# A change to a kernel

A Trainium2 kernel in Tile. Each change is traced through the code before it is run; then its result is given, and at the end why.

## The inputs

From the reference program:

~~~python
D_MODEL = 1024
BATCH = 1
SEQ = 512
DEPTH = 1
PLE_DIM = 256
MIX_WIDTH = D_MODEL
ATTN_WIDTH = MIX_WIDTH // 2
SGU_WIDTH = MIX_WIDTH - ATTN_WIDTH
HEAD_DIM = 64
N_ATTN_HEADS = ATTN_WIDTH // HEAD_DIM
N_SGU_GROUPS = 4
SGU_GROUP_DIM = SGU_WIDTH // N_SGU_GROUPS
SGU_CHUNK = 128
DILATION_PAIRS = ((128, 1), (512, 4), (2048, 16))
QBLK = 128
D_FF = ((8 * D_MODEL + 3 * 256 - 1) // (3 * 256)) * 256
PROJ_COLS = 3 * ATTN_WIDTH + 2 * SGU_WIDTH
EPS = 1e-6
NEG = -1e30
DEPTH_2 = 2
N_MIXERS = 2
N_A_LAYERS = (DEPTH_2 + 1) // 2
N_B_LAYERS = DEPTH_2 // 2
Q_BLOCK = 128
SB_HEADS = 16
SB_HEAD_DIM = D_MODEL // SB_HEADS
DSA_HEADS = 16
DSA_LATENT = 128
DSA_V_DIM = D_MODEL // DSA_HEADS
IDX_HEADS = 8
IDX_DIM = 64
TOPK_MAX = 256
DSA_IN = DSA_HEADS * DSA_LATENT + DSA_LATENT + IDX_HEADS * IDX_DIM + IDX_DIM + IDX_HEADS
NUM_BUCKETS = 32
MAX_DISTANCE = 128
FFN_DIM = 2816
CONV_W = 3
RMS_EPS = 1e-6
NEG_2 = -1e30
_drawn_inputs = setup_inputs
def setup_inputs(seed=0):
    out = dict(first_inputs(seed))
    for name, value in second_inputs(seed + 1).items():
        if name != "x":
            out[name + "_2"] = value
    return out
def setup_inputs(seed=0):
    import zlib
    import numpy as np
    out = dict(_drawn_inputs(seed))
    spreads = {}
    factors = {'sgu_ln_g': 3.478,
     'sgu_ln_b': 6.822,
     'b_pe_gate': 8.0,
     'ada_b_2': 6.372,
     'norm_mix_2': 6.356,
     'norm_ffn_2': 4.896,
     'dsa_q_norm_2': 8.0,
     'dsa_k_norm_2': 8.0,
     'rel_bias_2': 5.067,
     'ffn_conv_b_2': 8.0}
    for name, (base, spread) in spreads.items():
        noise = np.random.default_rng([zlib.crc32(name.encode()), seed]).standard_normal(out[name].shape)
        drawn = base * np.exp(spread * noise) if base else spread * noise
        out[name] = __import__('jax').numpy.asarray(drawn.astype(out[name].dtype))
    for name, factor in factors.items():
        out[name] = (out[name] * factor).astype(out[name].dtype)
    return out
~~~

## The kernel

This version passes the check below. Parts that the changes do not touch are left out, as marked.

~~~python
import math
from contextlib import ExitStack
import concourse.bass as bass
import concourse.tile as tile
from concourse import mybir
F32 = mybir.dt.float32
F32R = mybir.dt.float32r
BF16 = mybir.dt.bfloat16
AF = mybir.ActivationFunctionType
ALU = mybir.AluOpType
PSUM = bass.MemoryType.PSUM
P = 128
S = 512
NB = S // P
D = 1024
KD = D // P
DFF = 2816
KF = DFF // P
EPS = 1e-6
NEG = -1e30
SENT = -3.0e38
TOPK = 128
AH, SBH, DH, IH = 8, 16, 16, 8
UNIT = 1024
BANKS = {"mm": 3, "sc": 2, "po": 1}
COLS = {}
# ... lines 27 to 36 left out
NCOLS = _n
def t5_buckets():
    out = []
    for n in range(S):
        if n < 16:
            out.append(n)
        else:
            v = 16 + int(math.log(n / 16) / math.log(128 / 16) * 16)
            out.append(min(v, 31))
    return out
class K:
    def __init__(self, tc, a, stop=99):
        self.tc, self.nc, self.a, self.stop = tc, tc.nc, a, stop
        self.n = 0
        self.turn = 0
    def t(self, pool, shape, dt=F32, tag="t", bufs=None):
        self.n += 1
        return pool.tile(list(shape), dt, name=f"{tag}_{self.n}", tag=tag, bufs=bufs)
    def unit(self, src, widths=(512, 512), eng=None):
        nc = self.nc
        n = sum(widths)
        raw = self.t(self.wp, [P, UNIT], F32, "raw", bufs=4)
        nc.sync.dma_start(raw[:, :n], src[:, :n])
        out, c = [], 0
        for w in widths:
            hi = self.t(self.wp, [P, 512], F32R, "whi", bufs=7)
            lo = self.t(self.wp, [P, 512], F32R, "wlo", bufs=7)
            nc.scalar.copy(hi[:, :w], raw[:, c:c + w])
            (eng or nc.vector).tensor_sub(lo[:, :w], raw[:, c:c + w], hi[:, :w].bitcast(F32))
            out.append((hi, lo))
            c += w
        return out
    def mm3(self, out, wh, wl, xh, xl, start, stop):
        mm = self.nc.tensor.matmul
        mm(out, wl, xh, start=start, stop=False)
        mm(out, wh, xh, start=False, stop=False)
        mm(out, wh, xl, start=False, stop=stop)
    def units(self, srcs):
        nc = self.nc
        raws, out = [], [[] for _ in srcs]
        for src in srcs:
            raws.append(self.t(self.wp, [P, UNIT], F32, "raw", bufs=4))
            nc.sync.dma_start(raws[-1], src)
        for j in range(2):
            for raw, o in zip(raws, out):
                hi = self.t(self.wp, [P, 512], F32R, "whi", bufs=7)
                lo = self.t(self.wp, [P, 512], F32R, "wlo", bufs=7)
                part = raw[:, j * 512:(j + 1) * 512]
                nc.scalar.copy(hi, part)
                nc.vector.tensor_sub(lo, part, hi.bitcast(F32))
                o.append((hi, lo))
        return out
    def slabs(self, pss, parts, xs, m=P, per=4, first=True, last=True):
        for k, (xh, xl) in enumerate(xs):
            s = slice(k % per * m, k % per * m + m)
            for ps, w in zip(pss, parts):
                hi, lo = w[k // per]
                self.mm3(ps, hi[:, s], lo[:, s], xh, xl, first and k == 0, last and k == len(xs) - 1)
    def tokmajor(self, pss, srcs, xs):
        w = []
        for k in range(KD):
            xh, xl = xs(k) if callable(xs) else xs[k]
            if k % 2 == 0:
                w = self.unit(srcs[k // 2])
            hi, lo = w[k % 2]
            for tb in range(NB):
                ts = slice(tb * P, (tb + 1) * P)
                self.mm3(pss[tb], xh[:, ts], xl[:, ts], hi, lo, k == 0, k == KD - 1)
    def bank(self, tag):
        return self.t(self.pp, [P, S], F32, tag, bufs=BANKS[tag])
    def any_ps(self):
        self.turn = (self.turn + 1) % 5
        return self.bank("sc" if self.turn > 2 else "mm")
    def mm_ps(self):
        return self.bank("mm")
    def sc_ps(self):
        return self.bank("sc")
    def tr_ps(self):
        return self.t(self.pp, [P, 2, S], F32, "tt", bufs=1)[:, 0, :]
    def four(self):
        return [self.bank("mm"), self.bank("mm"), self.bank("mm"), self.bank("po")]
    def add_square(self, acc, src, pool=None, tag="acc", eng=None):
        if acc is None:
            return self.square(src, self.t(pool or self.sp, [P, S], F32, tag, bufs=1))
        (eng or self.nc.gpsimd).tensor_add(acc, acc, self.square(src))
        return acc
    def square(self, src, out=None):
        sq = self.t(self.sp, [P, S], F32, "sq", bufs=2) if out is None else out
        self.nc.scalar.activation(sq, src, AF.Square)
        return sq
# ... lines 127 to 142 left out
    def stats(self, src, ones, out=None, bcast=True):
        nc = self.nc
        pc = self.tr_ps()
        for tb in range(NB):
            nc.tensor.matmul(pc[:, tb:tb + 1], src[:, tb * P:(tb + 1) * P], ones[:, 0:1], start=True, stop=True)
        ms = self.t(self.sp, [P, NB], F32, "ms", bufs=2)
        nc.vector.tensor_scalar(ms, pc[:, :NB], EPS, None, op0=ALU.add)
        rc = self.t(self.sp, [P, NB], F32, "rc", bufs=3)
        nc.gpsimd.tensor_tensor(rc, ms, self.mhalf[:, :NB], op=ALU.pow)
        if not bcast:
            return rc, None
        pb = self.tr_ps()
        for tb in range(NB):
            nc.tensor.matmul(pb[:, tb * P:(tb + 1) * P], rc[:, tb:tb + 1].to_broadcast([P, P]),
                             self.ident, start=True, stop=True)
        if out == "psum":
            return rc, pb
        if out == "bc":
            R = self.t(self.cp, [P, D], F32, "bc", bufs=1)[:, :S]
            nc.vector.tensor_copy(R, pb)
            return rc, R
        R = self.t(self.sp, [P, S], F32, "R", bufs=1) if out is None else out
        nc.vector.tensor_copy(R, pb)
        return rc, R
    def split(self, src, i, kind="h", pool=None):
        pool = pool or self.xp
        hi = self.t(pool, [P, S], F32R, f"{kind}h{i}", bufs=1)
        lo = self.t(pool, [P, S], F32R, f"{kind}l{i}", bufs=1)
        self.nc.scalar.copy(hi, src)
        self.nc.vector.tensor_sub(lo, src, hi.bitcast(F32))
        return hi, lo
    def split_scaled(self, src, col, i, kind="h", pool=None):
        pool = pool or self.xp
        hi = self.t(pool, [P, S], F32R, f"{kind}h{i}", bufs=1)
        lo = self.t(pool, [P, S], F32R, f"{kind}l{i}", bufs=1)
        self.nc.scalar.activation(hi, src, AF.Copy, scale=col)
        self.nc.vector.scalar_tensor_tensor(lo, src, col, hi.bitcast(F32), op0=ALU.mult, op1=ALU.subtract)
        return hi, lo
    def col(self, name, i=0):
        c = COLS[name] + i
        return self.consts[:, c:c + 1]
    def build(self):
        tc, nc, a = self.tc, self.nc, self.a
        with ExitStack() as ctx:
            cp = ctx.enter_context(tc.tile_pool(name="const", bufs=1))
            self.wp = ctx.enter_context(tc.tile_pool(name="w", bufs=1))
            self.xp = ctx.enter_context(tc.tile_pool(name="x", bufs=1))
            self.sp = ctx.enter_context(tc.tile_pool(name="small", bufs=1))
            self.dp = ctx.enter_context(tc.tile_pool(name="dram", bufs=1, space=bass.MemoryType.DRAM))
            self.pp = ctx.enter_context(tc.tile_pool(name="banks", bufs=1, space=PSUM))
            self.cp = cp
            X = [self.t(self.xp, [P, S], F32, f"X{k}") for k in range(KD)]
# ... lines 195 to 199 left out
            nc.gpsimd.affine_select(self.ident, self.ident, pattern=[[-1, P]], compare_op=ALU.not_equal,
                                    fill=1.0, base=0, channel_multiplier=1)
            self.ones1k = self.t(cp, [P, 1], F32, "ones1k")
            nc.vector.memset(self.ones1k, 1.0 / D)
            self.ones512 = self.t(cp, [P, 1], F32, "ones512")
            nc.vector.memset(self.ones512, 1.0 / 512)
            self.ones128 = self.t(cp, [P, 1], F32, "ones128")
            nc.vector.memset(self.ones128, 1.0 / 128)
# ... lines 208 to 214 left out
            self.c_row = self.dp.tile([1, D], F32, name="c_row", tag="c_row")
# ... lines 216 to 220 left out
            X, M, R = self.mixer_a(X)
# ... lines 222 to 239 left out
    def dump(self, X):
        for k in range(KD):
            self.nc.sync.dma_start(self.a["out"][:, k], X[k])
    def mixer_a(self, X):
        tc, nc, a = self.tc, self.nc, self.a
        xs = []
        def take(k):
            if k:
                nc.sync.dma_start(X[k], a["x"][:, k])
            xs.append(self.split_scaled(X[k], self.col("ln_pre_mix", k), k))
            return xs[k]
        with ExitStack() as ctx:
            mp = ctx.enter_context(tc.tile_pool(name="mixa", bufs=1))
            gctx = ctx.enter_context(ExitStack())
            pm2 = gctx.enter_context(tc.tile_pool(name="gate", bufs=1))
# ... lines 255 to 258 left out
            for k in range(KD):
                acc = self.add_square(acc, X[k])
            rc0, R0 = self.stats(acc, self.ones1k)
            pv = self.four()
            self.tokmajor(pv, [w0[8 + i] for i in range(4)], xs)
            V = []
# ... lines 265 to 269 left out
            nc.scalar.dma_start(wmT, a["wsT"])
            nc.gpsimd.affine_select(wmT, wmT, pattern=[[0, 4], [1, P]], compare_op=ALU.is_ge, fill=0.0,
                                    base=0, channel_multiplier=-1)
            bsr = self.t(pm2, [1, 512], F32, "bsr")
            nc.scalar.dma_start(bsr, a["b_spatial"])
            onesr = self.t(pm2, [1, P], F32, "onesr")
            nc.vector.memset(onesr, 1.0)
            lnb = self.t(pm2, [P, P], F32, "lnb")
            nc.scalar.dma_start(lnb, a["sgu_ln_b"].to_broadcast([P, P]))
            zt, mv = [], self.t(pm2, [P, 16, 2], F32, "mv")
            for tb in range(NB):
                z = self.t(pm2, [P, 512], F32, f"z{tb}")
                nc.scalar.activation(z, pz[tb], AF.Gelu_apprx_tanh, scale=rc0[:, tb:tb + 1])
                for g in range(4):
                    st = self.t(pm2, [P, 6], F32, "bnst", bufs=4)
                    nc.vector.bn_stats(st, z[:, g * P:(g + 1) * P])
                    nc.vector.bn_aggr(mv[:, tb * 4 + g, :], st)
                zt.append(z)
            lnr = self.t(pm2, [P, 16], F32, "lnr")
            nc.vector.tensor_scalar(lnr, mv[:, :, 1], EPS, None, op0=ALU.add)
            lnr2 = self.rsqrt(lnr, "lnr2", 1, pool=pm2)
            pr = self.sc_ps()
            for g in range(4):
                gs = slice(g * P, (g + 1) * P)
                nc.tensor.matmul(pr[:, gs], lnb, wmT[:, g, :], start=True, stop=False)
                nc.tensor.matmul(pr[:, gs], onesr, bsr[:, gs], start=False, stop=True)
            RB = self.t(pm2, [P, 4, P], F32, "RB")
            nc.scalar.copy(RB, pr.rearrange("p (g i) -> p g i", g=4))
            for tb in range(NB):
                for g in range(4):
                    gs, c = slice(g * P, (g + 1) * P), tb * 4 + g
                    nc.vector.tensor_scalar(zt[tb][:, gs], zt[tb][:, gs], mv[:, c, 0:1], lnr2[:, c:c + 1],
                                            op0=ALU.subtract, op1=ALU.mult)
            sacc, ms = None, [None] * 8
            for g in range(4):
                pu = self.mm_ps()
                self.slabs([pu], [self.unit(w0[4 + g])], xs)
                u = self.t(pm2, [P, S], F32, "u", bufs=2)
                nc.vector.tensor_mul(u, pu, R0)
                nc.scalar.activation(u, u, AF.Gelu_apprx_tanh)
                pmx = self.sc_ps()
                for tb in range(NB):
                    nc.tensor.matmul(pmx[:, tb * P:(tb + 1) * P], zt[tb][:, g * P:(g + 1) * P], wmT[:, g, :],
                                     start=True, stop=True)
                m = self.t(pm2, [P, S], F32, "m", bufs=2)
                nc.vector.scalar_tensor_tensor(m.rearrange("p (b i) -> p b i", b=NB),
                                               pmx.rearrange("p (b i) -> p b i", b=NB), self.col("sgu_ln_g"),
                                               RB[:, g:g + 1, :].to_broadcast([P, NB, P]), op0=ALU.mult, op1=ALU.add)
                nc.vector.tensor_mul(u, u, m)
                ms[4 + g] = self.split_scaled(u, self.col("sgu_out_norm", g), 4 + g, "m", mp)
                sacc = self.add_square(sacc, u, mp, "sacc")
            dist, base = self.dilated_bias(pm2, mp)
            gctx.close()
            at = ctx.enter_context(tc.tile_pool(name="atta", bufs=1))
            qz = self.padded(at)
            self.rel_bias(at)
            aacc, ks = [None], {}
            def project(i, j):
                ps = self.mm_ps()
                self.slabs([ps], [self.unit(w0[12 + 2 * i + j])], xs)
                if j == 0:
                    for h in range(2):
                        hs = slice(h * 64, h * 64 + 64)
                        nc.vector.scalar_tensor_tensor(qz[i % 2][hs, h, :], ps[hs], -0.125, R0[hs], op0=ALU.mult, op1=ALU.mult)
                else:
                    ks[i] = self.t(at, [P, S], F32, "k", bufs=2)
                    nc.vector.tensor_mul(ks[i], ps, R0)
            def weights(h):
                A = []
                Bt = self.t(at, [P, S], F32, "Bt", bufs=2)
                nc.vector.scalar_tensor_tensor(Bt, dist, 2.0 ** (-8.0 * (h + 1.0) / AH), base, op0=ALU.mult, op1=ALU.add)
                for qb in range(NB):
                    L = (qb + 1) * P
                    ps = self.sc_ps()
                    nc.tensor.matmul(ps[:, :L], qz[h // 2 % 2][:, h % 2, qb * P:(qb + 1) * P], ks[h // 2][:, :L], start=True, stop=True)
                    sb = self.t(at, [P, S], F32, "sb", bufs=2)
                    nm = self.t(at, [P, 1], F32, "nm", bufs=3)
                    nc.vector.tensor_tensor_reduce(sb[:, :L], ps[:, :L], Bt[:, S - L:], scale=1.0,
                                                   scalar=3.0e38, op0=ALU.add, op1=ALU.min, accum_out=nm)
                    A.append(self.softmax(at, sb, nm, L, -1.0))
                return A
            def apply(i, A):
                o = self.av(at, A, lambda kb, h: V[kb][:, (2 * i + h) * 64:(2 * i + h + 1) * 64], nc.scalar.copy)
                ms[i] = self.split_scaled(o, self.col("attn_out_norm", i), i, "m", mp)
                aacc[0] = self.add_square(aacc[0], o)
            todo = [(i, j) for i in range(4) for j in range(2)]
            for _ in range(4):
                project(*todo.pop(0))
            self.attend(AH // 2, weights, apply, lambda h: todo and project(*todo.pop(0)))
            aacc = aacc[0]
            Rs = self.t(mp, [P, S], F32, "Rs")
            self.stats(sacc, self.ones512, out=Rs)
            M, macc = [], None
            for n in range(8):
                ps = self.mm_ps()
                self.slabs([ps], [self.unit(a["w_out"][n][:, 512:], (512,))], ms[4:])
                m = self.t(self.xp, [P, S], F32, f"hh{n}", bufs=1)
                nc.vector.tensor_mul(m, ps, Rs)
                M.append(m)
            Ra = self.t(mp, [P, S], F32, "Rs")
            self.stats(aacc, self.ones512, out=Ra)
            for n in range(8):
                ps = self.mm_ps()
                self.slabs([ps], [self.unit(a["w_out"][n][:, :512], (512,))], ms[:4])
                m = self.t(at, [P, S], F32, "sb", bufs=2)
                nc.vector.tensor_mul(m, ps, Ra)
                nc.vector.tensor_add(M[n], M[n], m)
                macc = self.add_square(macc, M[n], eng=nc.vector if n == 7 else None)
                if n:
                    nc.scalar.mul(M[n - 1], M[n - 1], self.col("ln_post_mix", n - 1))
            nc.scalar.mul(M[7], M[7], self.col("ln_post_mix", 7))
        _, R = self.stats(macc, self.ones1k, out="bc")
        return X, M, R
    def attend(self, pairs, weights, apply, fill):
        A = [weights(0), weights(1)]
        for i in range(pairs):
            nxt = [weights(2 * i + 2), weights(2 * i + 3)] if i + 1 < pairs else None
            apply(i, A)
            A = nxt
            fill(2 * i)
            fill(2 * i + 1)
    def padded(self, pool):
        out = []
        for b in range(2):
            q = self.t(pool, [P, 2, S], F32, f"qz{b}")
            self.nc.gpsimd.memset(q[64:, 0, :], 0.0)
            self.nc.gpsimd.memset(q[:64, 1, :], 0.0)
            out.append(q)
        return out
    def post(self, X, M, R, k):
        self.nc.vector.tensor_mul(M[k], M[k], R)
        self.nc.vector.tensor_add(X[k], X[k], M[k])
    def dilated_bias(self, pool, keep):
        nc = self.nc
        dist = self.t(keep, [P, S], F32, "dist")
        nc.gpsimd.iota(dist, pattern=[[-1, S]], base=S - P, channel_multiplier=1, allow_small_or_imprecise_dtypes=True)
        cnt = self.t(pool, [P, S], F32, "cnt")
        nc.vector.memset(cnt, 0.0)
        nc.vector.tensor_scalar(cnt, dist, 128.0, None, op0=ALU.is_le)
        for r in (4, 16):
            eq = self.t(pool, [P, S], F32, "eq", bufs=1)
            di = self.t(pool, [P, S], mybir.dt.int32, "di", bufs=1)
            nc.gpsimd.iota(di, pattern=[[-1, S]], base=S, channel_multiplier=1)
            nc.vector.tensor_single_scalar(di, di, r - 1, op=ALU.bitwise_and)
            nc.vector.tensor_copy(eq, di)
            nc.vector.tensor_scalar(eq, eq, 0.0, None, op0=ALU.is_equal)
            nc.vector.tensor_add(cnt, cnt, eq)
        base = self.t(keep, [P, S], F32, "lbase")
        t2 = self.t(pool, [P, S], F32, "lt2")
        nc.vector.tensor_scalar(base, cnt, 0.0, 1e30, op0=ALU.is_equal, op1=ALU.mult)
        for c in (2, 3):
            nc.vector.tensor_scalar(t2, cnt, float(c), -math.log(c), op0=ALU.is_equal, op1=ALU.mult)
            nc.vector.tensor_add(base, base, t2)
        nc.gpsimd.affine_select(base, base, pattern=[[-1, S]], compare_op=ALU.is_ge, fill=1e30,
                                base=S - P, channel_multiplier=1)
        return dist, base
    def softmax(self, pool, sb, nm, L, sign):
        nc = self.nc
        e = self.t(pool, [P, L], F32, f"A{L}", bufs=4)
        den = self.t(pool, [P, 1], F32, "den", bufs=3)
        nc.scalar.activation(e, sb[:, :L], AF.Exp, bias=nm, scale=sign, accum_out=den)
        rd = self.t(pool, [P, 1], F32, "rd", bufs=2)
        nc.vector.reciprocal(rd, den)
        nc.vector.tensor_scalar(e, e, rd, None, op0=ALU.mult)
        return e
    def av(self, pool, A, V, copy):
        nc = self.nc
        out = self.bank("po")
        for kb in range(NB):
            n = S - kb * P
            pt = self.t(self.pp, [P, 2, S], F32, "tt", bufs=1)
            for h in range(2):
                for qb in range(kb, NB):
                    nc.tensor.transpose(pt[:, h, (qb - kb) * P:(qb - kb + 1) * P], A[h][qb][:, kb * P:(kb + 1) * P], self.ident)
            at = self.t(pool, [P, 2, S], F32, "AT", bufs=2)
            copy(at[:, :, :n], pt[:, :, :n])
            for h in range(2):
                nc.tensor.matmul(out[h * 64:h * 64 + 64, kb * P:], V(kb, h), at[:, h, :n], start=kb == 0, stop=kb == NB - 1)
        return out
    def ffn_a(self, X, M, R):
        tc, nc, a = self.tc, self.nc, self.a
        acc, xs = None, []
        with tc.tile_pool(name="ffn", bufs=1) as fp:
            ps = self.four()
            w = self.units([a["w_gate_up"][i] for i in range(4)])
            for k in range(KD):
                self.post(X, M, R, k)
                xs.append(self.split_scaled(X[k], self.col("ln_pre_ffn", k), k))
            self.slabs(ps, w, xs)
            for k in range(KD):
                acc = self.add_square(acc, X[k])
            _, R = self.stats(acc, self.ones1k)
            self.ada = self.ada_steps(0)
            hs = []
            for n in range(KF):
                if n > 1:
                    for j in range(2):
                        ps.append(self.any_ps())
                        self.slabs(ps[-1:], [self.unit(a["w_gate_up"][2 * n + j])], xs)
                        self.step()
                pg, pu = ps[:2]
                ps = ps[2:]
                g = self.t(fp, [P, S], F32, "g", bufs=2)
                nc.vector.tensor_mul(g, pg, R)
                nc.scalar.activation(g, g, AF.Silu)
                u = self.t(fp, [P, S], F32, "u", bufs=2)
                nc.vector.tensor_mul(u, pu, R)
                nc.gpsimd.tensor_mul(g, g, u)
                hs.append(self.split(g, n, "H", fp))
            es = []
            for k in range(2):
                e = self.t(self.sp, [P, S], F32, "sq", bufs=2)
                nc.scalar.dma_start(e, a["p"][:, k])
                hi = self.t(fp, [P, S], F32R, "g", bufs=2)
                lo = self.t(fp, [P, S], F32R, "u", bufs=2)
                nc.scalar.copy(hi, e)
                nc.vector.tensor_sub(lo, e, hi.bitcast(F32))
                es.append((hi, lo))
            M, macc = [], None
            for n in range(8):
                ps = self.down(a["w_down"][n], hs)
                m = self.t(self.xp, [P, S], F32, f"hh{n}", bufs=1)
                nc.scalar.copy(m, ps)
                M.append(m)
                macc = self.add_square(macc, m, eng=nc.vector if n == 7 else None)
                nc.scalar.mul(m, m, self.col("ln_post_ffn", n))
                self.step(2)
            _, R = self.stats(macc, self.ones1k, out="psum")
            E = []
            for n in range(8):
                if n % 4 == 0:
                    w = self.unit(a["w_pe_proj"][n // 4], (512, 512))
                ps = self.bank("sc" if n % 2 else "mm")
                hi, lo = w[n % 4 // 2]
                c = n % 2 * 256
                self.slabs([ps], [[(hi[:, c:], lo[:, c:])]], es)
                e = self.t(fp, [P, S], F32, f"Hh{n}", bufs=1)
                nc.scalar.copy(e, ps)
                E.append(e)
            ps = self.four()
            w = self.units([a["w_pe_gate"][i] for i in range(4)])
            xs = []
            for k in range(KD):
                self.post(X, M, R, k)
                xs.append(self.split(X[k], 8 + k, "H", fp))
            if self.stop == 2:
                return "stop"
            self.begin()
            for n in range(8):
                if n == 0:
                    self.slabs(ps, w, xs)
                elif n > 3:
                    ps = [self.mm_ps()]
                    self.slabs(ps, [self.unit(a["w_pe_gate"][n])], xs)
                g = self.t(fp, [P, S], F32, "g", bufs=2)
                nc.scalar.activation(g, ps.pop(0), AF.Sigmoid, bias=self.col("b_pe_gate", n))
                nc.vector.tensor_mul(g, g, E[n])
                nc.vector.tensor_add(X[n], X[n], g)
                self.finish(X, n, 0)
                self.step()
    def down(self, src, hs):
        ps = self.any_ps()
        w = self.unit(src[:, :1024]) + self.unit(src[:, 1024:2048]) + self.unit(src[:, 2048:], (512, 256))
        self.slabs([ps], [w], hs)
        return ps
    def broadcast_row(self, src):
        cb = self.t(self.cp, [P, D], F32, "bc", bufs=1)
        self.nc.sync.dma_start(cb, src)
        return cb
    def step(self, n=1):
        for _ in range(n):
            next(self.ada, None)
    def dots(self, jobs):
        nc, raw = self.nc, None
        for i, (src, row, out) in enumerate(jobs):
            raw = self.t(self.wp, [P, D], F32, "ada", bufs=1)
            nc.sync.dma_start(raw, src)
            yield
            nc.vector.tensor_tensor_reduce(raw, raw, row, scale=1.0, scalar=0.0, op0=ALU.mult, op1=ALU.add, accum_out=out)
    def ada_steps(self, l):
        nc, a = self.nc, self.a
# ... lines 551 to 555 left out
        for j, norm in enumerate(("norm_mix", "norm_ffn")):
            c = COLS[f"{norm}{l}"]
            nc.vector.scalar_tensor_tensor(self.A[2 * l + j], mod[:, 24 * j + 8:24 * j + 16], 1.0, self.consts[:, c:c + KD],
                                           op0=ALU.add, op1=ALU.mult)
        pt = self.tr_ps()
        nc.tensor.transpose(pt[:48, :P], mod, self.ident)
        rows = self.t(self.sp, [P, S], F32, "sq", bufs=2)[:48, :P]
        nc.scalar.copy(rows, pt[:48, :P])
        flat = self.dp.tile([48, P], F32, name=f"mods{l}", tag=f"mods{l}")
        nc.sync.dma_start(flat, rows)
# ... lines 566 to 569 left out
    def begin(self):
        self.acc, self.xd = None, []
    def finish(self, X, n, b):
        self.xd.append(self.split_scaled(X[n], self.A[b][:, n:n + 1], n))
        self.acc = self.add_square(self.acc, X[n])
    def residual(self, X, n, ps, l, gate, b):
        self.nc.vector.scalar_tensor_tensor(X[n], ps, self.mod[l][:, gate * 8 + n:gate * 8 + n + 1], X[n],
                                            op0=ALU.mult, op1=ALU.add)
        if b < 4:
            self.finish(X, n, b)
        else:
            self.nc.sync.dma_start(self.a["out"][:, n], X[n])
    def enter(self, X, b, ws):
        nc = self.nc
        pss = [self.bank("mm"), self.bank("mm"), self.bank("sc"), self.bank("po")]
        _, R = self.stats(self.acc, self.ones1k)
        self.slabs(pss, self.units(ws), self.xd)
        def slab(i, out=None):
            u = self.t(self.sp, [P, S], F32, "sq", bufs=2) if out is None else out
            nc.vector.tensor_mul(u, pss[i], R)
            nc.scalar.activation(u, u, AF.Identity, bias=self.bsh[b][:, i:i + 1])
            return u
        mod, sh = self.mod[b // 2], 24 * (b % 2)
        def operand(pool, tag):
            xs = []
            for k in range(KD):
                hi = self.t(self.xp, [P, S], F32R, f"hh{k}", bufs=1)
                lo = self.t(self.xp, [P, S], F32R, f"hl{k}", bufs=1)
                f = self.t(pool, [P, S], F32, tag(k), bufs=1)
                (nc.gpsimd if k % 4 else nc.vector).tensor_mul(f, X[k], R)
                nc.vector.tensor_scalar(f, f, self.A[b][:, k:k + 1], mod[:, sh + k:sh + k + 1], op0=ALU.mult, op1=ALU.add)
                nc.scalar.copy(hi, f)
                nc.vector.tensor_sub(lo, f, hi.bitcast(F32))
                xs.append((hi, lo))
            return xs
        return slab, operand
    def project(self, X, src, ms, l, gate, b):
        self.begin()
        for n in range(8):
            if n == 0:
                ps = [self.mm_ps() for _ in range(3)]
                self.slabs(ps, self.units([src[i] for i in range(3)]), ms)
            elif n > 2:
                ps = [self.mm_ps()]
                self.slabs(ps, [self.unit(src[n])], ms)
            self.residual(X, n, ps.pop(0), l, gate, b)
            self.step()
    def mixer_sb(self, X):
        tc, nc, a = self.tc, self.nc, self.a
        with tc.tile_pool(name="sb", bufs=1) as mp:
# ... lines 620 to 624 left out
            nc.vector.memset(dmask, 0.0)
            nc.gpsimd.affine_select(dmask, dmask, pattern=[[-1, P]], compare_op=ALU.is_gt, fill=NEG, base=0, channel_multiplier=1)
            dmaskb = self.t(mp, [P, P], BF16, "dmaskb")
            nc.vector.tensor_copy(dmaskb, dmask)
            zero = self.t(mp, [P, 1], F32, "zero")
            nc.vector.memset(zero, 0.0)
            V = [self.t(mp, [P, 1024], F32, f"v{tb}") for tb in range(NB)]
            qz, ks = self.padded(mp), {}
            def take(i, j, src):
                if j == 0:
                    for h in range(2):
                        hs = slice(h * 64, h * 64 + 64)
                        nc.scalar.mul(qz[i % 2][hs, h, :], src[hs], 0.125)
                else:
                    ks[i] = self.t(mp, [P, S], F32, "k", bufs=2)
                    nc.scalar.copy(ks[i], src)
# ... lines 641 to 644 left out
            def values(half):
                pv = [self.mm_ps(), self.mm_ps(), self.mm_ps(), self.sc_ps()]
                self.tokmajor(pv, [w[4 * half + i] for i in range(4)], xs)
                for tb in range(NB):
                    nc.scalar.copy(V[tb][:, half * 512:(half + 1) * 512], pv[tb])
            ms = []
            def weights(h):
                A = []
                for qb in range(NB):
                    L = (qb + 1) * P
                    ps = self.sc_ps()
                    nc.tensor.matmul(ps[:, :L], qz[h // 2 % 2][:, h % 2, qb * P:(qb + 1) * P], ks[h // 2][:, :L], start=True, stop=False)
                    nc.tensor.matmul(ps[:, L - P:L], identb, dmaskb, start=False, stop=True)
                    keep = self.t(mp, [P, S], F32, "keep", bufs=2)
                    nc.scalar.activation(keep[:, :L], ps[:, :L], AF.Sigmoid, scale=-1.0)
                    beta = self.t(mp, [P, L], F32, f"A{L}", bufs=4)
                    nc.scalar.activation(beta, ps[:, :L], AF.Sigmoid)
                    left = self.t(mp, [P, S], F32, "left", bufs=2)
                    nc.vector.tensor_tensor_scan(left[:, :L][:, ::-1], keep[:, :L][:, ::-1], zero.to_broadcast([P, L]), 1.0,
                                                 op0=ALU.mult, op1=ALU.add)
                    nc.gpsimd.tensor_mul(beta[:, :L - 1], beta[:, :L - 1], left[:, 1:L])
                    A.append(beta)
                return A
            def apply(i, A):
                o = self.av(mp, A, lambda kb, h: V[kb][:, (2 * i + h) * 64:(2 * i + h + 1) * 64], nc.vector.tensor_copy)
                ms.append(self.split(o, i, "m", mp))
            def fill(h):
                if h < 12:
                    i, j = h // 2 + 2, h % 2
                    pq = self.mm_ps()
                    self.slabs([pq], [self.unit(w[8 + 2 * i + j])], xs)
                    take(i, j, pq)
                if h == 5:
                    values(1)
# ... lines 679 to 683 left out
    def ffn_conv(self, X, l):
        tc, nc, a = self.tc, self.nc, self.a
        with tc.tile_pool(name="ffn", bufs=1) as fp:
# ... lines 687 to 717 left out
    def mixer_dsa(self, X):
        tc, nc, a = self.tc, self.nc, self.a
        with ExitStack() as ctx:
            Tw = self.Tw
            mp = ctx.enter_context(tc.tile_pool(name="dsa", bufs=1))
# ... lines 723 to 754 left out
            for qb in range(1, NB):
                L = (qb + 1) * P
                isc = self.t(mp, [P, L], F32, f"isc{qb}")
                for h in range(IH):
# ... lines 759 to 762 left out
                    if h == 0:
                        nc.vector.tensor_scalar(isc[:, :L], r[:, :L], wi[:, qb, 0:1], None, op0=ALU.mult)
                    else:
                        nc.vector.scalar_tensor_tensor(isc[:, :L], r[:, :L], wi[:, qb, h:h + 1], isc[:, :L],
                                                       op0=ALU.mult, op1=ALU.add)
                nc.gpsimd.affine_select(isc[:, L - P:L], isc[:, L - P:L], pattern=[[-1, P]], compare_op=ALU.is_ge,
                                        fill=NEG, base=0, channel_multiplier=1)
                work[qb] = isc
            def rounds(n):
                for _ in range(n):
                    for qb in range(1, NB):
                        L = (qb + 1) * P
                        m8 = self.t(mp, [P, 8], F32, "m8", bufs=8)
                        nc.vector.max(m8, work[qb][:, :L])
                        nc.vector.match_replace(work[qb][:, :L], m8, work[qb][:, :L], SENT)
# ... lines 778 to 780 left out
            def query(h, n):
                pq = self.mm_ps()
                self.slabs([pq], [self.unit(w[6 + h], eng=nc.gpsimd)], xs)
                q = self.t(mp, [P, S], F32, f"q{h}")
                nc.scalar.copy(q, pq)
                Q.append(q)
                rounds(n)
            def norms(h):
                pn = self.bank("po")
                sq = []
                for j in range(4):
                    sq.append(self.t(mp, [P, S], F32, "A512", bufs=4))
                    nc.scalar.activation(sq[j], Q[h - 3 + j], AF.Square)
                for j in range(4):
                    nc.tensor.matmul(pn[j * 32:(j + 1) * 32, :], ones32, sq[j], start=True, stop=True)
                rows = self.t(mp, [P, S], F32, "bm", bufs=2)
                nc.scalar.copy(rows, pn)
                pt = self.tr_ps()
                for qb in range(NB):
# ... lines 800 to 808 left out
            ll = self.t(mp, [P, S], F32R, "q15")
            nc.scalar.copy(lh, lat)
            nc.vector.tensor_sub(ll, lat, lh.bitcast(F32))
            wu = self.unit(a["dsa_w_uv"])
            V = [self.t(mp, [P, 1024], F32, f"v{tb}") for tb in range(NB)]
            for half in range(2):
                for tb in range(NB):
                    ts = slice(tb * P, (tb + 1) * P)
                    ps = self.mm_ps()
                    self.mm3(ps, lh[:, ts], ll[:, ts], wu[half][0], wu[half][1], True, True)
                    nc.scalar.copy(V[tb][:, half * 512:(half + 1) * 512], ps)
            for h in range(4, 8):
                query(h, 2)
            norms(7)
            pick = [None] * NB
            for qb in range(NB):
                L = (qb + 1) * P
                if qb == 0:
                    pk_ = self.t(mp, [P, L], F32, "pick0")
                    nc.vector.memset(pk_, 0.0)
                else:
                    pk_ = work[qb]
                    nc.vector.tensor_scalar(pk_[:, :L], work[qb][:, :L], SENT, NEG, op0=ALU.not_equal, op1=ALU.mult)
                nc.gpsimd.affine_select(pk_[:, L - P:L], pk_[:, L - P:L], pattern=[[-1, P]], compare_op=ALU.is_ge,
                                        fill=NEG, base=0, channel_multiplier=1)
                pick[qb] = pk_
            ms = []
            def weights(h):
                Th = self.t(mp, [P, S], F32, "Th", bufs=2)
                nc.sync.dma_start(Th, bass.AP(tensor=Tw.tensor, offset=Tw.offset + h * 1024, ap=[[1, P], [1, S]]))
                A = []
                for qb in range(NB):
                    L = (qb + 1) * P
                    ps = self.sc_ps()
                    nc.tensor.matmul(ps[:, :L], Q[h][:, qb * P:(qb + 1) * P], kn[:, :L], start=True, stop=True)
                    bm = self.t(mp, [P, S], F32, "bm", bufs=2)
                    nc.gpsimd.tensor_add(bm[:, :L], Th[:, :L][:, ::-1], pick[qb][:, :L])
                    sb = self.t(mp, [P, S], F32, "sb", bufs=2)
                    nc.vector.scalar_tensor_tensor(sb[:, :L], ps[:, :L], rq[h // 4][:, qb, h % 4:h % 4 + 1], bm[:, :L],
                                                   op0=ALU.mult, op1=ALU.add)
                    nm = self.t(mp, [P, 1], F32, "nm", bufs=4)
                    nc.vector.tensor_reduce(nm, sb[:, :L], axis=mybir.AxisListType.X, op=ALU.max, negate=True)
                    A.append(self.softmax(mp, sb, nm, L, 1.0))
                return A
            def apply(i, A):
                o = self.av(mp, A, lambda kb, h: V[kb][:, (2 * i + h) * 64:(2 * i + h + 1) * 64], nc.scalar.copy)
                hi = self.t(mp, [P, S], F32R, f"q{2 * i}")
                lo = self.t(mp, [P, S], F32R, f"q{2 * i + 1}")
                nc.scalar.copy(hi, o)
                nc.vector.tensor_sub(lo, o, hi.bitcast(F32))
                ms.append((hi, lo))
            def fill(h):
                if h < 8:
                    query(8 + h, 0)
                if h in (4, 8):
                    norms(h + 7)
            self.attend(DH // 2, weights, apply, fill)
            self.project(X, a["dsa_w_out"], ms, 1, 2, 3)
    def rel_bias(self, pool):
        nc, a = self.nc, self.a
        rb = self.t(self.cp, [DH, 32], F32, "rb")
        nc.gpsimd.dma_start(rb, a["rel_bias"])
        row = self.t(pool, [P, 2, S], F32, "AT", bufs=2).rearrange("p a b -> p (a b)")[:DH]
        b = t5_buckets()
        runs = []
        for x in range(1024):
            v = b[min(max(x - P + 1, 0), S - 1)]
            if runs and runs[-1][0] == v:
                runs[-1][2] = x + 1
            else:
                runs.append([v, x, x + 1])
        for v, x0, x1 in runs:
            nc.gpsimd.tensor_copy(row[:, x0:x1], rb[:, v:v + 1].to_broadcast([DH, x1 - x0]))
        self.Tw = self.dp.tile([DH, 1024], F32, name="Tw", tag="Tw")
        nc.gpsimd.dma_start(self.Tw, row)
def lay_out(i):
    import numpy as np
    def c(x):
        return np.ascontiguousarray(x)
    def fm(w):
        k, n = w.shape
        return c(w.reshape(k // P, P, n // P, P).transpose(2, 1, 0, 3).reshape(n // P, P, k))
    def tm(w):
        m = w.shape[1] // 512
        return c(w.reshape(4, 2, P, m, 512).transpose(3, 0, 2, 1, 4).reshape(4 * m, P, 1024))
    def pairs(a, b):
        return c(np.stack([fm(a), fm(b)], 1).reshape(-1, P, a.shape[0]))
    def cols(v):
        return v.reshape(-1, P).T
    i = {k: np.asarray(v) for k, v in i.items()}
    o = {}
    o["x"] = c(i["x"][0].T.reshape(KD, P, S).transpose(1, 0, 2))
    o["p"] = c(i["p"][0, 0].T.reshape(2, P, S).transpose(1, 0, 2))
    w = i["w_in"][0]
    o["w_in"] = c(np.concatenate([tm(w[:, 2048:]), fm(w[:, 1536:2048]), tm(w[:, 1024:1536]), pairs(w[:, :512], w[:, 512:1024])]))
    o["w_out"] = fm(i["w_out"][0])
    w = i["w_gate_up"][0]
    o["w_gate_up"] = pairs(w[:, :DFF], w[:, DFF:])
    o["w_down"] = fm(i["w_down"][0])
    o["w_pe_gate"] = fm(i["w_pe_gate"][0])
    o["w_pe_proj"] = c(fm(i["w_pe_proj"][0]).reshape(2, 4, P, 256).transpose(0, 2, 1, 3).reshape(2, P, UNIT))
    o["wsT"] = c(i["w_spatial"][0].transpose(2, 0, 1))
    o["b_spatial"] = c(i["b_spatial"][0].reshape(1, 512))
    o["sgu_ln_b"] = c(i["sgu_ln_b"][0].reshape(1, P))
    w = i["sb_w_in_2"][0]
    o["sb_w_in"] = c(np.concatenate([tm(w[:, 2048:]), pairs(w[:, :1024], w[:, 1024:2048])]))
    o["sb_w_out"] = fm(i["sb_w_out_2"][0])
    w = i["dsa_w_in_2"][0]
    last = w[:, 2688:2760].reshape(KD, P, 72).transpose(1, 0, 2).reshape(1, P, 576)
    last = np.concatenate([last, np.zeros((1, P, 448), np.float32)], 2)
    o["dsa_w_in"] = c(np.concatenate([fm(w[:, 2048:2176]), fm(w[:, 2176:2688]), last, fm(w[:, :2048])]))
    o["dsa_w_uv"] = c(i["dsa_w_uv_2"][0].transpose(1, 0, 2).reshape(P, 1024))
    o["dsa_w_out"] = fm(i["dsa_w_out_2"][0])
    o["rel_bias"] = c(i["rel_bias_2"].T)
    o["ffn_w_up"] = c(np.stack([pairs(w[:, :DFF], w[:, DFF:]) for w in i["ffn_w_up_2"]]))
    o["ffn_w_down"] = c(np.stack([fm(w) for w in i["ffn_w_down_2"]]))
    o["ada_w"] = c(i["ada_w_2"].transpose(0, 2, 1).reshape(2, 48, P, D))
    o["c"] = c(i["c_2"].reshape(1, D))
    sb, ds, up = i["sb_w_in_2"][0], i["dsa_w_in_2"][0], i["ffn_w_up_2"]
    first = []
    for l in range(2):
        if l == 0:
            first += [sb[:, x:x + P] for x in (0, 1024, P, 1024 + P)]
        else:
            first += [ds[:, 2048 + x:2048 + x + P] for x in (0, P, 2 * P, 3 * P)]
        first += [up[l][:, x:x + P] for x in (0, DFF, P, DFF + P)]
    o["w_first"] = c(np.stack([f.T for f in first]).reshape(4, 4, P, D))
    parts = {
        "norm_mix0": i["norm_mix_2"][0], "norm_mix1": i["norm_mix_2"][1],
# ... lines 938 to 940 left out
    }
    o["conv"] = c(np.concatenate([i["ffn_conv_w_2"], i["ffn_conv_b_2"][:, None]], 1).reshape(2, 4, 44, P).transpose(0, 3, 1, 2))
    o["consts"] = c(np.concatenate([cols(parts[n] if n in parts else i[n]) for n in COLS], 1))
    return o
def kernel(_stop=99, **inputs):
    import numpy as np
    import concourse.bacc as bacc
    from concourse.bass_utils import run_bass_kernel_spmd
    nc = bacc.Bacc("TRN2", target_bir_lowering=False, num_devices=1)
    arrays, args = {}, {}
    for name, v in lay_out(inputs).items():
        arrays[f"in_{name}"] = v
        args[name] = nc.dram_tensor(f"in_{name}", v.shape, mybir.dt.from_np(v.dtype), kind="ExternalInput").ap()
    args["out"] = nc.dram_tensor("out_x", (P, KD, S), F32, kind="ExternalOutput").ap()
# ... lines 955 to 957 left out
    got = r.results[0]["out_x"]
    return np.ascontiguousarray(got.transpose(1, 0, 2).reshape(1, D, S).transpose(0, 2, 1))
~~~

## The check

Each version is built for the chip and then run in the instruction-level simulator with its race detector on. The run must end, and the outputs must be finite and agree with the reference within bounds. A version can fail by a data race, a semaphore race, a deadlock, NaN or inf, wrong values, a read of memory that it has not written, or a refusal by the build. The simulator fills memory that was never written with NaN and refuses most reads of bytes that still belong to an earlier tile. Tile gives a tile its slot at its first write; tiles of one tag take their slots in the order in which the code first writes them, while other ready work may be reordered; a deadlock over slots is found when the kernel is built.

## Change 1, to the kernel above

~~~diff
--- before.py
+++ after.py
@@ -300,7 +300,7 @@
                     gs, c = slice(g * P, (g + 1) * P), tb * 4 + g
                     nc.vector.tensor_scalar(zt[tb][:, gs], zt[tb][:, gs], mv[:, c, 0:1], lnr2[:, c:c + 1],
                                             op0=ALU.subtract, op1=ALU.mult)
-            sacc, ms = None, [None] * 8
+            sacc, gated, ms = None, [], [None] * 8
             for g in range(4):
                 pu = self.mm_ps()
                 self.slabs([pu], [self.unit(w0[4 + g])], xs)
@@ -315,15 +315,15 @@
                 nc.vector.scalar_tensor_tensor(m.rearrange("p (b i) -> p b i", b=NB),
                                                pmx.rearrange("p (b i) -> p b i", b=NB), self.col("sgu_ln_g"),
                                                RB[:, g:g + 1, :].to_broadcast([P, NB, P]), op0=ALU.mult, op1=ALU.add)
-                nc.vector.tensor_mul(u, u, m)
-                ms[4 + g] = self.split_scaled(u, self.col("sgu_out_norm", g), 4 + g, "m", mp)
-                sacc = self.add_square(sacc, u, mp, "sacc")
+                gated.append(self.t(mp, [P, S], F32, f"ml{4 + g}", bufs=1))
+                nc.vector.tensor_mul(gated[g], u, m)
+                sacc = self.add_square(sacc, gated[g], mp, "sacc")
             dist, base = self.dilated_bias(pm2, mp)
             gctx.close()
             at = ctx.enter_context(tc.tile_pool(name="atta", bufs=1))
             qz = self.padded(at)
             self.rel_bias(at)
-            aacc, ks = [None], {}
+            aacc, ks, outs = [None], {}, []
             def project(i, j):
                 ps = self.mm_ps()
                 self.slabs([ps], [self.unit(w0[12 + 2 * i + j])], xs)
@@ -350,44 +350,50 @@
                 return A
             def apply(i, A):
                 o = self.av(at, A, lambda kb, h: V[kb][:, (2 * i + h) * 64:(2 * i + h + 1) * 64], nc.scalar.copy)
-                ms[i] = self.split_scaled(o, self.col("attn_out_norm", i), i, "m", mp)
+                outs.append(self.t(mp, [P, S], F32, f"ml{i}", bufs=1))
+                nc.scalar.copy(outs[i], o)
                 aacc[0] = self.add_square(aacc[0], o)
+                if i == 1:
+                    Rs = self.t(mp, [P, S], F32, "Rs")
+                    self.stats(sacc, self.ones512, out=Rs)
+                    for g in range(4):
+                        normed(gated[g], Rs, "sgu_out_norm", 4 + g, g)
+            def normed(src, R, gain, i, g):
+                f = self.t(self.sp, [P, S], F32, "sq", bufs=2)
+                nc.vector.scalar_tensor_tensor(f, src, self.col(gain, g), R, op0=ALU.mult, op1=ALU.mult)
+                ms[i] = self.split(f, i, "m", mp)
             todo = [(i, j) for i in range(4) for j in range(2)]
             for _ in range(4):
                 project(*todo.pop(0))
             self.attend(AH // 2, weights, apply, lambda h: todo and project(*todo.pop(0)))
-            aacc = aacc[0]
-            Rs = self.t(mp, [P, S], F32, "Rs")
-            self.stats(sacc, self.ones512, out=Rs)
+            Ra = self.t(mp, [P, S], F32, "Rs")
+            self.stats(aacc[0], self.ones512, out=Ra)
+            for i in range(4):
+                normed(outs[i], Ra, "attn_out_norm", i, i)
+            ms = ms[4:] + ms[:4]
             M, macc = [], None
+            ps = [self.any_ps() for _ in range(4)]
+            self.slabs(ps, self.units([a["w_out"][n] for n in range(4)]), ms)
             for n in range(8):
-                ps = self.mm_ps()
-                self.slabs([ps], [self.unit(a["w_out"][n][:, 512:], (512,))], ms[4:])
-                m = self.t(self.xp, [P, S], F32, f"hh{n}", bufs=1)
-                nc.vector.tensor_mul(m, ps, Rs)
-                M.append(m)
-            Ra = self.t(mp, [P, S], F32, "Rs")
-            self.stats(aacc, self.ones512, out=Ra)
-            for n in range(8):
-                ps = self.mm_ps()
-                self.slabs([ps], [self.unit(a["w_out"][n][:, :512], (512,))], ms[:4])
-                m = self.t(at, [P, S], F32, "sb", bufs=2)
-                nc.vector.tensor_mul(m, ps, Ra)
-                nc.vector.tensor_add(M[n], M[n], m)
-                macc = self.add_square(macc, M[n], eng=nc.vector if n == 7 else None)
-                if n:
-                    nc.scalar.mul(M[n - 1], M[n - 1], self.col("ln_post_mix", n - 1))
-            nc.scalar.mul(M[7], M[7], self.col("ln_post_mix", 7))
+                if n > 3:
+                    ps = [self.any_ps()]
+                    self.slabs(ps, [self.unit(a["w_out"][n])], ms)
+                p = ps.pop(0)
+                macc = self.add_square(macc, p, eng=nc.vector if n == 7 else None)
+                M.append(self.t(self.xp, [P, S], F32, f"hh{n}", bufs=1))
+                nc.scalar.mul(M[n], p, self.col("ln_post_mix", n))
         _, R = self.stats(macc, self.ones1k, out="bc")
         return X, M, R
     def attend(self, pairs, weights, apply, fill):
         A = [weights(0), weights(1)]
         for i in range(pairs):
-            nxt = [weights(2 * i + 2), weights(2 * i + 3)] if i + 1 < pairs else None
+            nxt = []
+            for h in range(2):
+                fill(2 * i + h)
+                if i + 1 < pairs:
+                    nxt.append(weights(2 * i + 2 + h))
             apply(i, A)
             A = nxt
-            fill(2 * i)
-            fill(2 * i + 1)
     def padded(self, pool):
         out = []
         for b in range(2):
@@ -488,11 +494,9 @@
             M, macc = [], None
             for n in range(8):
                 ps = self.down(a["w_down"][n], hs)
-                m = self.t(self.xp, [P, S], F32, f"hh{n}", bufs=1)
-                nc.scalar.copy(m, ps)
-                M.append(m)
-                macc = self.add_square(macc, m, eng=nc.vector if n == 7 else None)
-                nc.scalar.mul(m, m, self.col("ln_post_ffn", n))
+                macc = self.add_square(macc, ps, eng=nc.vector if n == 7 else None)
+                M.append(self.t(self.xp, [P, S], F32, f"hh{n}", bufs=1))
+                nc.scalar.mul(M[n], ps, self.col("ln_post_ffn", n))
                 self.step(2)
             _, R = self.stats(macc, self.ones1k, out="psum")
             E = []
@@ -901,7 +905,8 @@
     o["p"] = c(i["p"][0, 0].T.reshape(2, P, S).transpose(1, 0, 2))
     w = i["w_in"][0]
     o["w_in"] = c(np.concatenate([tm(w[:, 2048:]), fm(w[:, 1536:2048]), tm(w[:, 1024:1536]), pairs(w[:, :512], w[:, 512:1024])]))
-    o["w_out"] = fm(i["w_out"][0])
+    w = i["w_out"][0]
+    o["w_out"] = fm(np.concatenate([w[512:], w[:512]]))
     w = i["w_gate_up"][0]
     o["w_gate_up"] = pairs(w[:, :DFF], w[:, DFF:])
     o["w_down"] = fm(i["w_down"][0])
~~~

### Trace

1. The hunks, in order.
 - H1 (`mixer_a`): adds the list `gated`.
 - H2: the SGU product goes to `gated[g]`, pool `mp`, tag `ml{4+g}`, with no split yet. Adds `outs`.
 - H3: `apply` copies the "po" bank to `outs[i]` (tag `ml{i}`). At i == 1 it runs the SGU statistics and four `normed` calls, using tags "Rs", "sq", `mh`, `ml`.
 - H3 continued: the attention halves are normed after `attend`. The two output-projection passes become one, over four `any_ps` banks and `units`; the square and gain read PSUM, and M has tags `hh{n}`.
 - H4 (`attend`): `fill` moves before each `weights`, and `apply` comes last. It serves three mixers.
 - H5 (`ffn_a`): the copy to SBUF is dropped, so square and gain read the bank.
 - H6 (`lay_out`): the row halves of `w_out` are swapped.

2. H1/H2: does `gated[g]` collide with the split that later takes the same tag? `normed(gated[g], ...)` calls `split(f, 4+g, "m", mp)`, whose `lo` has tag `ml4`..`ml7` and `bufs=1`. That `lo` can get its slot only when `gated[g]` is released. The readers of `gated[g]` are the Square in `add_square` and the `scalar_tensor_tensor` that writes `f`.
 - `lo` reads only `f` and `hi`, so both readers of `gated[g]` precede it and neither depends on it: no cycle.
 - Sizes agree: both are [P, 512] at 4 bytes. The former `split_scaled` used the same `mh`/`ml` tags, so `mp` does not grow.
 - `gated` is in `mp`, not in `pm2`, so `gctx.close()` leaves it alive.

3. Names in H2/H3. `apply` calls `normed`, which is defined below it in the same function, but the first call comes from `attend`, after the definition. `ms`, `gated`, `outs` and `sacc` are cells of `mixer_a`. `ms = ms[4:] + ms[:4]` rebinds the cell only after the last `normed`. `outs.append` runs for i = 0, 1, 2, 3, so `outs[i]` is the element just appended.

4. Values of `normed`: `f = src * col(gain, g) * R`. Previously the gain was in the split and `Rs` was multiplied after the matmul. `stats` broadcasts a per-token factor equally over partitions, and the matmul contracts partitions, so the factor commutes. The indices are (`sgu_out_norm`, g) into `ms[4+g]` and (`attn_out_norm`, i) into `ms[i]`, as before. All tensor operands are full-partition SBUF tiles on VectorE, and the scalar is a [P, 1] column of `consts`: legal.

5. Slots inside `apply(1)`. "sq" has two slots; each `f` is freed by its `lo`, and each square by the gpsimd add.
 - `stats(sacc, out=Rs)` takes "tt" twice: `pc` is released by the `ms` add, then `pb` follows. The `tt` tile of `av(1)` is released by its last copy.
 - `R0` (tag "R") is untouched because `out=Rs` is given.
 - The second "Rs" tile, `Ra`, waits for the four SGU `normed` reads, all earlier in the code.
 - The "po" bank is freed by the copy and the Square, both on ScalarE, which the Trainium skill lets read PSUM.

6. H4 in `mixer_a`. Before `attend`, `project` has made pairs 0 and 1.
 - i=0: `fill(0)` is `project(2,0)`, writing `qz[0]`. Its readers, `weights(0)` and `weights(1)`, are already in the code. Then `weights(2)` reads `qz[1]`, `ks[1]`. `fill(1)` makes `ks[2]` in the slot of `ks[0]`, whose readers are also earlier. `weights(3)`, `apply(0)`.
 - i=1: `fill(2)` writes `qz[1]` after `weights(2)`, `weights(3)`. `weights(4)` reads `qz[0]`, `ks[2]`, both written at i=0. `fill(3)` puts `ks[3]` in the slot of `ks[1]`.
 - i=2: `todo` is empty; `weights(6)`, `weights(7)` read pair 3, complete.
 - i=3: `nxt` is empty; `apply(3)` uses the pair-3 weights.
 Each `A{L}` tag holds at most two pairs, four tiles, equal to `bufs=4`.

7. H4 in `mixer_sb`. `fill(2i+h)` makes pair i+2 in `qz[i%2]`, while `weights` reads pair i+1 in the other: same pattern as step 6. `values(1)` at `fill(5)` (i=2) writes V columns 512 on. The first reader is head 8, in `apply(4)`. Its four banks are three "mm" and one "sc"; the second "sc" slot remains. The call to `attend` is left out and is not guessed at.

8. H4 in `mixer_dsa`: is `norms(11)` now in a place where it jams? It runs in `fill(4)`, i=2, after `query(12)`, so Q[8..11] exist.
 - It takes four tiles of "A512" (`bufs=4`), while `weights(4)` and `weights(5)` hold two that only the later `apply(2)` frees.
 - `sq[0]`, `sq[1]` take the two free slots. The matmul of j=0 needs only `sq[0]` and the "po" bank. "po" was last held by `apply(1)`, earlier and independent. That matmul releases `sq[0]`, so `sq[2]` proceeds, then `sq[3]`. No cycle.
 - Before the change, `weights(6)` and `weights(7)` held two slots at that point: the same count.
 - `norms(15)` in `fill(8)` meets two held tiles of heads 8 and 9 likewise.

9. `rq` under the earlier `norms`. `norms(11)` now precedes `weights(6)` and `weights(7)`, which read `rq[1]`. The allocation of `rq` is left out. `rq[0]` and `rq[1]` must coexist already, since `norms(7)` runs before `weights(0)`, and the `norms(3)` result is read by `weights(0)`..`weights(3)`. Even with two slots, `rq[2]` would take that of `rq[0]`, last read by `weights(3)` at i=0. `rq[3]` would take that of `rq[1]`, last read at i=2, before i=4. Either closes. First read of `rq[2]` is `weights(8)` at i=3, after `fill(4)`. First read of `rq[3]` is `weights(12)` at i=5, after `fill(8)`.

10. `apply(i)` in `mixer_dsa` reuses tags `q{2i}`, `q{2i+1}`. Q[2i] is read by `weights(2i)` and by `norms`. For i=4, `norms(11)` is at i=2; for i=6 and i=7, `norms(15)` is at i=4. `ll` under "q15" is read before `attend`, and `query(15)` is `fill(7)`. Closed.

11. H3 projection. `units` of four needs eight "whi" tiles against seven slots. The first four are the j=0 halves, used by slabs k=0..3. The eighth copy waits for the first half's tile, freed by the k=3 matmul, which needs only the SGU halves, `ms[0..3]` of the reordered list. No matmul for k<4 needs the eighth: no deadlock.
 - `any_ps` gives "sc" for turns 3 and 4 and "mm" for 0, 1, 2. Any four in a row contain at most three "mm" and two "sc", within `BANKS`. From turn 0: mm, mm, sc, sc; n=4 gets mm; n=5 gets mm once bank 0 has been read by Square and mul.
 - Each bank is a full 2 KiB tile with one group, so no `start` disturbs another group.

12. H3/H6 alignment. The new `w_out` blocks 0..3 come from rows 512 on, and `ms` is reordered to `ms[4:] + ms[:4]`. `slabs` uses `w[k // 4]`, so k=0..3 meets SGU and k=4..7 attention. Rows match. `a["w_out"][n]` is [128, 1024], matching the `raw` tile.

13. M and macc. `add_square(macc, p)` squares the ungained bank, then `scalar.mul` writes `hh{n}` with the gain; the former order also squared before the gain. `hh{n}` held the `xs` highs, last read in `fill(3)`. "acc" is freed by `stats(aacc[0])` before `macc` starts. gpsimd touches only SBUF `acc` and `sq`.

14. H5 is the same: the bank from `down` is read twice by ScalarE, then freed. The changed `turn` phase in `ffn_a` (eight more calls, 3 mod 5) changes only which tag is next. Each loop trip consumes its two banks before asking for others, and two consecutive draws fit any phase.

15. Weighing. No fault was found. The riskiest access is `norms` drawing four "A512" slots with two held, closed by the j=0 matmul needing only `sq[0]`. Next is the `ml` slot reuse, closed by `f` being the last reader of `gated[g]`. What remains are left-out lines in `norms` and `mixer_sb`. The forecast is a pass.

Verdict before the run: it passes the check (chance of passing: 88 in 100).

### Result

The version passed the check.

## Why change 1 passed

A near version deadlocked:

~~~text
DeadlockException: Deadlock detected!
Tile ada_669_2458 (needed by I-2459, InstDMACopy from kernel.py::550) is waiting for a slot of tag 'ada' of pool 'w' (bufs=1); all of that tag's slots are held by ada_662_2420.
Tile raw_534_1809 (needed by I-1810, InstDMACopy from kernel.py::79) is waiting for a slot of tag 'raw' of pool 'w' (bufs=4); all of that tag's slots are held by raw_530_1801, raw_531_1803, raw_532_1805, raw_533_1807.
If the tiles on a line above must be live at the same time, raise bufs= for their tag or give some of them another tag.
  line 960, in kernel: with tile.TileContext(nc) as tc:
~~~

From that version to this one:

~~~diff
--- before.py
+++ after.py
@@ -373,8 +373,8 @@
             ms = ms[4:] + ms[:4]
             M, macc = [], None
-            ps = [self.any_ps() for _ in range(5)]
-            self.slabs(ps, self.units([a["w_out"][n] for n in range(5)]), ms)
+            ps = [self.any_ps() for _ in range(4)]
+            self.slabs(ps, self.units([a["w_out"][n] for n in range(4)]), ms)
             for n in range(8):
-                if n > 4:
+                if n > 3:
                     ps = [self.any_ps()]
                     self.slabs(ps, [self.unit(a["w_out"][n])], ms)
~~~

The tightest place is the new call `self.units([a["w_out"][n] for n in range(4)])`. `units` starts every `raw` DMA before any split, and tag "raw" has `bufs=4`. Four sources just fit.

The near version passed five. Its fifth tile waits, as the message says of `raw_534_1809`, while `raw_530` to `raw_533` hold all four slots. `raw_530` is released only after its second half is read, in the j=1 pass. That copy writes the sixth "whi" tile. The fifth, written in the j=0 pass, must read `raw_534`. Tiles of one tag are first written in code order, so the sixth cannot overtake the fifth, and the cycle closes: fifth raw, fifth "whi", sixth "whi", release of the first raw. The rule comes from the check's statement on tags and from the code's loop order; the message confirms the slots. The `ada` line is likely a consequence.

With four, the j=0 pass writes four "whi" tiles with all raws loaded, so j=1 can start. Its eighth "whi" tile waits for the first of seven slots, which the k=3 matmul for the first bank frees after only j=0 tiles are used. Five banks would also have fitted (three "mm", two "sc"), so the banks were not the limit.

On a chip. No chip run of this version is shown, and a pass in the simulator leaves that open.

The trace in hindsight. The forecast was right. Step 11 came nearest to deciding it: it counted eight "whi" tiles against seven slots correctly, and the banks too, but never counted the four "raw" tiles against `bufs=4`, the limit the near version crossed. Step 15 ranked the "A512" draw in `norms` riskiest; that draw closes as step 8 says, but the edge lay in `units`. Steps 7 and 9 leaned on left-out lines, the `attend` call of `mixer_sb` and the allocation of `rq`; the pass settles both for the simulator.

To carry over. When a call passes more sources to a helper that loads them all before splitting in two passes, count the sources against the load tag's `bufs`, and check whether the slot's release lies behind a tile of another tag that itself needs the waiting load.
